# A change to a kernel

A Trainium2 kernel in Tile. Each change is traced through the code before it is run; then its result is given, and at the end why.

## The inputs

From the reference program:

~~~python
D_MODEL = 1024
BATCH = 1
SEQ = 512
DEPTH = 2
GRID_W = 64
CTX_LEN = 256
N_MIXERS = 2
N_HEADS = 16
HEAD_DIM = D_MODEL // N_HEADS
NA_KH = 8
NA_KW = 16
NA_QCB = NA_KW
NA_KCB = 2 * NA_KW
WA_KV_HEADS = 4
WA_GROUPS = N_HEADS // WA_KV_HEADS
WA_WINDOW = 128
WA_BLOCK = 128
D_FF = 2816
FFN_RES = 0.5
ROPE_BASE = 10000.0
N_MOD = 9
ALPHA = (2 * DEPTH) ** 0.25
BETA = (8 * DEPTH) ** -0.25
LN_EPS = 1e-5
NEG_INF = -1e30
N_NA_LAYERS = (DEPTH + 1) // 2
N_WA_LAYERS = DEPTH // 2
kernel_name = "hybrid_natten_swa_macaron_deepnorm"
_drawn_inputs = setup_inputs
def setup_inputs(seed: int = 0) -> dict:
    key = jax.random.key(seed)
    ks = jax.random.split(key, 16)
    f32 = jnp.float32
    dq = N_HEADS * HEAD_DIM
    dkv = WA_KV_HEADS * HEAD_DIM
    def nrm(k, shape, s):
        return jax.random.normal(k, shape, f32) * s
    return {
        "x": nrm(ks[0], (BATCH, SEQ, D_MODEL), 1.0),
        "c": nrm(ks[1], (BATCH, D_MODEL), 1.0),
        "ctx": nrm(ks[2], (BATCH, CTX_LEN, D_MODEL), 1.0),
        "c_ctx": nrm(ks[3], (D_MODEL,), 1.0),
        "w_mod": nrm(ks[4], (DEPTH, D_MODEL, N_MOD * D_MODEL), 0.5 * D_MODEL ** -0.5),
        "b_mod": nrm(ks[5], (DEPTH, N_MOD * D_MODEL), 0.02),
        "ln_g": 1.0 + nrm(ks[6], (DEPTH, 3, D_MODEL), 0.02),
        "ln_b": nrm(ks[7], (DEPTH, 3, D_MODEL), 0.02),
        "ffn_w_in": nrm(ks[8], (DEPTH, 2, D_MODEL, 2 * D_FF), D_MODEL ** -0.5),
        "ffn_w_out": nrm(ks[9], (DEPTH, 2, D_FF, D_MODEL), BETA * D_FF ** -0.5),
        "na_w_qkv": nrm(ks[10], (N_NA_LAYERS, D_MODEL, 3 * dq), D_MODEL ** -0.5),
        "na_w_o": nrm(ks[11], (N_NA_LAYERS, dq, D_MODEL), BETA * dq ** -0.5),
        "na_rpb": nrm(ks[12], (N_NA_LAYERS, N_HEADS, 2 * NA_KH - 1, 2 * NA_KW - 1), 0.1),
        "wa_w_qkv": nrm(ks[13], (N_WA_LAYERS, D_MODEL, dq + 2 * dkv), D_MODEL ** -0.5),
        "wa_w_o": nrm(ks[14], (N_WA_LAYERS, dq, D_MODEL), BETA * dq ** -0.5),
        "wa_sinks": nrm(ks[15], (N_WA_LAYERS, N_HEADS), 0.5),
    }
def setup_inputs(seed=0):
    import zlib
    import numpy as np
    out = dict(_drawn_inputs(seed))
    spreads = {}
    factors = {'ctx': 165.672, 'b_mod': 8.0, 'na_rpb': 58.878, 'wa_sinks': 178.929, 'c_ctx': 3.771}
    for name, (base, spread) in spreads.items():
        noise = np.random.default_rng([zlib.crc32(name.encode()), seed]).standard_normal(out[name].shape)
        drawn = base * np.exp(spread * noise) if base else spread * noise
        out[name] = __import__('jax').numpy.asarray(drawn.astype(out[name].dtype))
    for name, factor in factors.items():
        out[name] = (out[name] * factor).astype(out[name].dtype)
    return out
~~~

## The kernel

This version passes the check below. Parts that the changes do not touch are left out, as marked.

~~~python
import math
from contextlib import ExitStack
import concourse.bass as bass
import concourse.tile as tile
from concourse import mybir
from concourse._compat import with_exitstack
F32 = mybir.dt.float32
F32R = mybir.dt.float32r
BF16 = mybir.dt.bfloat16
I32 = mybir.dt.int32
AF = mybir.ActivationFunctionType
ALU = mybir.AluOpType
AX = mybir.AxisListType
PSUM = bass.MemoryType.PSUM
DRAM = bass.MemoryType.DRAM
P = 128
D = 1024
DT = D // P
NL = 512
NC = 256
NT = NL + NC
FF = 2816
NF = FF // P
NCH = NF // 2
EPS = 1e-5
ALPHA = 4.0 ** 0.25
BIG = 1e30
NH = 16
SLABS = 12
# ... lines 30 to 33 left out
def hybrid_kernel(ctx: ExitStack, tc: tile.TileContext, h0, cc, crow, wmod, wmodt, bmod, lnp, wst,
                  rpbp, nmask, sinks, ropec, rmat, ident, wmask, out):
    nc = tc.nc
    cp = ctx.enter_context(tc.tile_pool(name="cp", bufs=1))
    rp = ctx.enter_context(tc.tile_pool(name="rp", bufs=1))
    wp = ctx.enter_context(tc.tile_pool(name="wp", bufs=1))
    tp = ctx.enter_context(tc.tile_pool(name="tp", bufs=1))
    pp = ctx.enter_context(tc.tile_pool(name="pp", bufs=1, space=PSUM))
    dp = ctx.enter_context(tc.tile_pool(name="dp", bufs=1, space=DRAM))
    banks = {"mm": 2, "s": 2, "c": 2, "t": 1, "o": 1}
    def bank(tag, nm):
        return pp.tile([P, 512], F32, tag=tag, name=nm, bufs=banks[tag])
    def t2(nm, tag="t2"):
        return tp.tile([P, 512], F32, tag=tag, name=nm, bufs={"t2": 6, "ln": 2, "sl": 2}[tag])
# ... lines 48 to 53 left out
    bmod_sb = cp.tile([P, 2, 72], F32, name="bmod_sb")
    nc.scalar.dma_start(bmod_sb[:], bmod[:])
    lnp_sb = cp.tile([P, 2, 6, DT], F32, name="lnp_sb")
# ... lines 57 to 59 left out
    onesd = cp.tile([P, P], F32, name="onesd")
# ... lines 61 to 63 left out
    mod = [cp.tile([P, 72, 2], F32, name=f"mod{i}") for i in range(2)]
# ... lines 65 to 68 left out
    zspare = rp.tile([P, NL], F32, name="zspare")
    uh = [rp.tile([P, NT], F32R, name=f"uh{d}") for d in range(DT)]
    ul = [rp.tile([P, NT], F32R, name=f"ul{d}") for d in range(DT)]
    def zt(d, c0, c1):
        return zl[d][:, c0:c1] if c1 <= NL else z[d][:, c0:c1]
# ... lines 74 to 77 left out
        raw = wp.tile([P, 512], F32, tag="wr", name=f"wr{nm}", bufs=RAWS)
# ... lines 79 to 82 left out
    def split_w(hi, lo, src, mem=None, eng=nc.gpsimd):
# ... lines 84 to 89 left out
    ph, phase_of = {}, [None, ExitStack()]
    def phase(x):
        if phase_of[0] != x:
# ... lines 93 to 95 left out
            ph[x] = phase_of[1].enter_context(tc.tile_pool(name=f"ph{x}", bufs=1, reuse_waits="tile"))
    def wunit(slabs=False, again=None, adding=False):
# ... lines 98 to 101 left out
        for q in range(4):
# ... lines 103 to 105 left out
            if slabs:
                hi, lo = [ph["S"].tile([P, 512], F32R, tag="slab", name=f"w{x}{nm}", bufs=SLABS) for x in "hl"]
            else:
                hi, lo = ring_pair(nm)
            split_w(hi, lo, raw, mem if adding else None)
            hs.append(hi)
            ls.append(lo)
        return hs, ls
    def kw(w, k, c0, c1):
# ... lines 115 to 124 stand in the diff
            mm3(ps, kw(w, kk, m0, m0 + P), [t[kk][:, c0:c1] for t in (uh, ul)], k == 0, k == DT - 1)
    def gemv(layer, ch, pieces, tag):
        nm = f"{layer}_{ch}"
        ps = bank(tag, f"gm{nm}")
# ... lines 129 to 144 left out
    def gemv_bg(layer, ch):
        pieces = []
        for q in range(8):
            t = t2(f"wm{layer}_{ch}_{q}").rearrange("p (a b) -> p a b", a=1)
            nc.sync.dma_start(t[:], wmod[ch, q // 4, :, q % 4:q % 4 + 1, :])
# ... lines 150 to 183 stand in the diff
        while bg and pace[1] >= 1:
            pace[1] -= 1
            if next(bg[0][1], "end") == "end":
                bg.pop(0)
    def mvec(layer, m):
        return mod[layer][:, m * 8:m * 8 + 8, :]
    def derive(layer, ln, mlayer, m, q=None):
        nm = f"{layer}_{ln}_{mlayer}_{m}_{q}"
        sl = slice(0, DT) if q is None else slice(q * 2, q * 2 + 2)
        n = sl.stop - sl.start
        sc = cp.tile([P, n, 2], F32, name=f"sc{nm}")
        nc.vector.tensor_scalar(out=sc[:], in0=mvec(mlayer, m + 1)[:, sl, :], scalar1=1.0, scalar2=None, op0=ALU.add)
        if ln is None:
            return sc, mvec(mlayer, m)[:, sl, :], None, None
        bi = cp.tile([P, n, 2], F32, name=f"bi{nm}")
        g = lnp_sb[:, 0, layer * 3 + ln, :]
        b = lnp_sb[:, 1, layer * 3 + ln, :]
        nc.vector.tensor_tensor(out=bi[:], in0=sc[:], in1=b[:, :, None].broadcast_to([P, DT, 2]), op=ALU.mult)
        nc.vector.tensor_tensor(out=bi[:], in0=bi[:], in1=mvec(mlayer, m), op=ALU.add)
        nc.vector.tensor_tensor(out=sc[:], in0=sc[:], in1=g[:, :, None].broadcast_to([P, DT, 2]), op=ALU.mult)
        ag = cp.tile([P, DT], F32, name=f"ag{nm}")
        ab = cp.tile([P, DT], F32, name=f"ab{nm}")
        nc.vector.tensor_scalar(out=ag[:], in0=g, scalar1=ALPHA, scalar2=None, op0=ALU.mult)
        nc.vector.tensor_scalar(out=ab[:], in0=b, scalar1=ALPHA, scalar2=None, op0=ALU.mult)
        return sc, bi, ag, ab
    def gate(layer, m, w):
        gt = cp.tile([P, DT, 2], F32, name=f"gt{layer}_{m}")
        nc.vector.tensor_scalar(out=gt[:], in0=mvec(layer, m), scalar1=w, scalar2=None, op0=ALU.mult)
        return gt
# ... lines 213 to 216 left out
    def mod_out(nm, d, c0, c1, st, prm, rm=False, dd=None):
# ... lines 218 to 220 left out
        zs = zt(d, c0, c1)
        s1, s2 = sc[:, dd, st:st + 1], bi[:, dd, st:st + 1]
# ... lines 223 to 225 left out
            uf = gp.tile([P, 256], F32, tag="gs", name=f"uf{nm}_{d}", bufs=6)
# ... lines 227 to 230 left out
        uo, uv, lo, zv = uh[d][:, c0:c1], uf[:, :n], ul[d][:, c0:c1], zs
# ... lines 232 to 238 left out
        return hi, nc.vector.tensor_tensor(out=lo, in0=uv, in1=uo.bitcast(F32), op=ALU.subtract)
    def keep(d, c0, c1, prm, rm=False):
        zs = zt(d, c0, c1)
        if rm:
            room = zspare[:] if d == 0 else z[d - 1][:, 0:NL]
            nc.gpsimd.tensor_scalar(out=rowm(room), in0=rows(zs), scalar1=prm[2][:, d:d + 1], scalar2=prm[3][:, d:d + 1],
                                    op0=ALU.mult, op1=ALU.add)
            zl[d] = room
        elif prm[2] is None:
            nc.gpsimd.tensor_scalar(out=zs, in0=zs, scalar1=ALPHA, scalar2=0.0, op0=ALU.mult, op1=ALU.add)
        else:
            nc.gpsimd.tensor_scalar(out=zs, in0=zs, scalar1=prm[2][:, d:d + 1], scalar2=prm[3][:, d:d + 1],
                                    op0=ALU.mult, op1=ALU.add)
    def behind(x, y):
# ... lines 253 to 261 stand in the diff
        nc.vector.tensor_scalar(out=y.bitcast(I32), in0=ve.bitcast(I32), scalar1=-0.5, scalar2=float(0x5F3759DF),
                                op0=ALU.mult, op1=ALU.add)
        for _ in range(3):
            nc.vector.tensor_tensor(out=t, in0=ve, in1=y, op=ALU.mult)
            nc.vector.scalar_tensor_tensor(out=t, in0=t, scalar=-0.5, in1=y, op0=ALU.mult, op1=ALU.mult)
            last_rstd[0] = nc.vector.scalar_tensor_tensor(out=y, in0=t, scalar=1.5, in1=y, op0=ALU.add, op1=ALU.mult)
# ... lines 268 to 274 stand in the diff
        a = src(0, accs[0])
        for d in range(1, split):
            add(nc.gpsimd, accs[0], a, src(d, None))
            a = accs[0]
        a = src(split, part)
        for d in range(split + 1, DT):
            if d == DT - 1:
                add(nc.vector, part, a, accs[0])
            add(nc.vector, accs[1] if d == DT - 1 else part, a, src(d, None))
            a = part
        return accs[1]
    def spread(nm, y, n, tag):
# ... lines 287 to 292 stand in the diff
        nj = n // P
        pm = bank(tags[0], f"pm{nm}")[:, :n]
        for d in range(DT):
            nc.tensor.matmul(pm, onesd[:], zt(d, c0, c1), start=d == 0, stop=d == DT - 1)
        pv = bank(tags[1], f"pv{nm}")
        nc.tensor.matmul(pv[:, :nj], idn[:], zero[:, :nj], start=True, stop=False)
        for d in range(DT):
            zs = center(d, c0, c1, pm)
            sq = t2(f"sq{nm}_{d}", "ln")[:, :n]
# ... lines 302 to 305 left out
        ve = tp.tile([P, 4], F32, tag="ve", name=f"ve{nm}", bufs=2)[:, :nj]
        nc.vector.tensor_scalar(out=ve, in0=pv[:, :nj], scalar1=EPS, scalar2=None, op0=ALU.add)
        pr, _ = spread(nm, rstd(nm, ve, nj), n, tags[2])
        def norm(d):
            return nc.vector.tensor_tensor(out=zt(d, c0, c1), in0=zt(d, c0, c1), in1=pr, op=ALU.mult)
        return norm
    prev_ln, kept = [None], []
# ... lines 313 to 341 stand in the diff
            if d >= 2:
                behind(x, done[d - 2][0])
# ... lines 344 to 353 stand in the diff
    def ffn(nm, groups, gt, mid, post, units=(), opened={}, head=None, apart=None):
        units = list(units)
        head = head or groups
        def unit(slabs=False):
            return units.pop(0) if units else wunit(slabs)
        def av(w, f, g, gh, gl, ps=None, k0=0):
            c0, c1, st = g
            n = c1 - c0
            if ps:
                pa, pv = ps
# ... lines 364 to 371 stand in the diff
            nc.scalar.copy(gh[:, c0:c1], pv[:, :n])
            nc.vector.tensor_tensor(out=gl[:, c0:c1], in0=pv[:, :n], in1=gh[:, c0:c1].bitcast(F32), op=ALU.subtract)
        turn = [0]
# ... lines 375 to 389 stand in the diff
            return t[:, 0:nb * 256].rearrange("p (a s b) -> p s a b", s=2, b=P)[:, h]
# ... lines 391 to 405 stand in the diff
            op(nc.vector, x1, x1, (ul[j], 1), ALU.add)
            op(nc.vector, x1, x1, (ul[j], 0), ALU.subtract)
# ... lines 408 to 432 stand in the diff
            for j in range(4):
                for x, t in enumerate((uh, ul)):
                    nc.sync.dma_start(half(t[j], 1).bitcast(F32), saved[x, j].rearrange("p (a b) -> p a b", b=P))
# ... lines 436 to 454 left out
        def seven(un, u, gh, gl):
# ... lines 456 to 463 left out
            def op(out, x, y, o=ALU.add):
                last[0] = nc.vector.tensor_tensor(out=out, in0=x, in1=y, op=o)
# ... lines 466 to 470 left out
            va, vb = [ph["T"].tile([P, 384], F32, tag=f"y{i}", name=f"y{i}{un}", bufs=2 - i)[:, 0:n2] for i in range(2)]
# ... lines 472 to 489 left out
            op(x, va, x, ALU.subtract)
            finish(x, sa, 0)
            tick()
# ... lines 493 to 501 stand in the diff
            if not r and 0 < ci < NCH - 2:
                phase("T")
                pace[0] = each * weight[ci] / (4 if ci < s0 else 14)
# ... lines 505 to 511 stand in the diff
                    w = wunit(again=u, adding=True)
                    if ci == NCH - 3:
# ... lines 514 to 516 left out
                for i in range(2):
                    seven(f"{nm}_{ci}_{i}", wpos[0] + i, *gs[i])
                    while i == 0 and late_downs:
                        late_downs.pop()()
                late_downs.append(lagging)
# ... lines 522 to 535 stand in the diff
            cn = f"r{ci[1]}" if r else f"{ci}"
            gs = [[gp.tile([P, NT], F32R, tag="gs", name=f"g{x}{nm}_{cn}_{i}", bufs=6) for x in "hl"] for i in range(2)]
# ... lines 538 to 549 stand in the diff
                dn(b)
                post(1)
# ... lines 552 to 554 left out
            elif ci == NCH - 1:
                avs((a, 0), (a, 1))
                dn(a)
                avs((b, 0), (b, 1))
# ... lines 559 to 569 stand in the diff
                dn(a)
                dn(b)
# ... lines 572 to 575 left out
    def wo_pairs(nm, w, os, groups, gt, tags, base=0):
        for c0, c1, st in groups:
            for d in range(DT):
                pd = bank(tags[d % len(tags)], f"po{nm}_{c0}_{d}")[:, :c1 - c0]
# ... lines 580 to 585 stand in the diff
        if evq[0] % 2:
            nc.scalar.copy(out, in_)
        else:
            nc.vector.tensor_copy(out, in_)
    def slab(nm):
        return ph["S"].tile([P, NT], F32R, tag="slab", name=nm, bufs=SLABS)
    LOW, HIGH = slice(0, 64), slice(64, 128)
    def stack_q(q0, q1, c0, c1, src, scale):
        for q, hi, lo in ((q0, LOW, HIGH), (q1, HIGH, LOW)):
# ... lines 595 to 606 left out
    def v_tiles(nm, w, js=range(NT // P), tags=("mm",)):
        res = []
        for j in js:
# ... lines 610 to 615 stand in the diff
        return res
    def vtile(nm):
        return ph["S"].tile([P, 256], F32, tag="v", name=nm, bufs=9)
    def transpose(nm, p, order, tags):
        trq[0] += 1
        pt = bank(tags[trq[0] % len(tags)], f"tp{nm}")
        for j, s in enumerate(order):
            nc.tensor.transpose(pt[:, j * P:(j + 1) * P], p[:, s * P:(s + 1) * P], idn[:])
        n = len(order) * P
        evac(p[:, :n], pt[:, :n])
        return p
# ... lines 627 to 633 stand in the diff
    def scale_p(p, r):
        nc.gpsimd.tensor_scalar(out=p, in0=p, scalar1=r, scalar2=0.0, op0=ALU.mult, op1=ALU.add)
    def small(tag, nm):
        return tp.tile([P, 2], F32, tag=tag, name=nm, bufs=4)
# ... lines 638 to 644 left out
    def bias_tables():
        for r in range(8):
            behind(nc.sync.dma_start(xd[:, r], rpbp[:, :, 7 - r:15 - r]), loaded[0])
# ... lines 648 to 654 stand in the diff
            qk = [[slab(f"n{x}{qd}_{pr}") for x in ("q0", "q1", "k0", "k1", "l0", "l1")] for pr in range(2)]
            def half(pr, c0, c1, again=None):
                if ws[pr] is None or again is not None:
                    ws[pr] = wunit(again=again)
                sl = qk[pr]
# ... lines 660 to 671 stand in the diff
                vt = v_tiles(f"n{qd}", wv, range(4), ("mm", "c"))
                half(0, NL, NT, i0)
                half(1, NL, NT, i0 + 1)
                vt += v_tiles(f"n{qd}", wv, range(4, 6), ("mm", "c"))
# ... lines 676 to 689 left out
        def lat(qd, pr, st, oh, ol, cbs=range(4)):
# ... lines 691 to 695 left out
                nb = gp.tile([P, 3, 256], F32, tag="gs", name=f"nb{hh}_{cbs[0]}", bufs=6)
# ... lines 697 to 705 left out
            for cb in cbs:
                pts = []
                qc = slice(cb * P, (cb + 1) * P)
                for h in range(2):
# ... lines 710 to 716 left out
                    nc.vector.tensor_tensor_reduce(out=ps[:, 0:256], in0=ps[:, 0:256], in1=nbs[h][:, (0, 1, 1, 2)[cb], :],
                                                   scale=1.0, scalar=BIG, op0=ALU.add, op1=ALU.min, accum_out=m[:, 1:2])
# ... lines 719 to 722 left out
                    scale_p(p[:], l[:, 0:1])
                    pts.append(transpose(nm, p, range(4), ("t", "c")))
# ... lines 725 to 730 stand in the diff
            qk, vt, mx = st
            sl = qk[pr]
# ... lines 733 to 755 left out
            return [[gp.tile([P, NT], F32R, tag="gs", name=f"o{x}{qd}_{pr}", bufs=6) for x in "hl"] for pr in range(2)]
        st = proj(0)
        for qd in range(3):
            os = o_tiles(qd)
# ... lines 760 to 762 left out
            st = proj(qd + 1)
            if qd < 2:
                wo_pairs(f"n{qd}", wunit(), os, g2, gt, ("c", "mm"))
# ... lines 766 to 775 stand in the diff
            cself(3, pr, st, *room[2][pr])
        lat3(0, 0)
# ... lines 778 to 781 left out
        wo3(0)
        lat3(1, 0)
# ... lines 784 to 796 stand in the diff
            nc.sync.dma_start(t[:], ropec[:, i, :])
            rc.append(t)
# ... lines 799 to 801 left out
        def rope(nm, ps, scale):
# ... lines 803 to 808 left out
            nc.gpsimd.tensor_tensor(out=qe[:], in0=qe[:], in1=rc[0][:], op=ALU.mult)
            nc.vector.tensor_tensor(out=sn[:], in0=qe[:], in1=sn[:], op=ALU.add)
# ... lines 811 to 822 stand in the diff
            qs = []
# ... lines 824 to 829 stand in the diff
            return qs
        qs = proj(0)
        for i in range(2):
            ps = bank("mm", f"wkc{i}")
# ... lines 834 to 840 stand in the diff
            po = bank("o", f"wo{s}_{bs[0]}")
            def sink(h):
                return nsink[:, hd + 4 * h:hd + 4 * h + 1]
            for b in bs:
# ... lines 845 to 849 left out
                split = nw + NC > 512
# ... lines 851 to 884 left out
                for h in range(2):
# ... lines 886 to 889 left out
                    else:
                        nc.vector.tensor_tensor(out=lh, in0=lh, in1=le[:, h:h + 1], op=ALU.add)
                    nc.vector.reciprocal(lh, lh)
# ... lines 893 to 902 stand in the diff
                    return t[:, (kp * 2 + h) * 64:(kp * 2 + h + 1) * 64]
# ... lines 904 to 909 stand in the diff
            return [[gp.tile([P, NT], F32R, tag="gs", name=f"wo{x}{u}_{i}", bufs=6) for x in "hl"] for i in range(2)]
        for u in range(3):
            os = o_tiles(u)
            for i in range(2):
                attn(u * 2 + i, qs[i], *[t[:, 0:NL] for t in os[i]])
            qs = proj(u + 1)
            wo_pairs(f"w{u}", wunit(), os, [(0, NL, 0)], gt, ("mm",))
        os = o_tiles(3)
# ... lines 918 to 927 stand in the diff
    first, opened = [], []
    def open_av():
# ... lines 930 to 933 left out
        for (c0, c1, _), ps in zip(g2, opened[f]):
# ... lines 935 to 938 left out
    with tc.tile_pool(name="pre", bufs=1) as fp:
# ... lines 940 to 962 left out
        step_av(3, 0)
        step_av(3, 1)
# ... lines 965 to 1012 stand in the diff
    return w.reshape(DT, P, 256).transpose(1, 0, 2).reshape(P, 2048)
def _r_unit(w):
# ... lines 1015 to 1034 left out
        for ci in range(NCH):
# ... lines 1036 to 1040 left out
    wq = na_w_qkv[0]
    for qd in range(4):
        for pr in range(2):
# ... lines 1044 to 1051 left out
    wq = wa_w_qkv[0]
# ... lines 1053 to 1069 left out
    for v, cb in enumerate((0, 1, 3)):
# ... lines 1071 to 1080 left out
    rm = np.zeros((P, P), f)
# ... lines 1082 to 1097 left out
def kernel(**inputs):
# ... lines 1099 to 1106 left out
    for name in _NAMES:
        a = _np.ascontiguousarray(lay[name])
        arrays[f"in_{name}_dram"] = a
        args.append(nc.dram_tensor(f"in_{name}_dram", a.shape, _mybir.dt.from_np(a.dtype), kind="ExternalInput").ap())
    args.append(nc.dram_tensor("out_0_dram", (P, DT, NL), F32, kind="ExternalOutput").ap())
# ... lines 1112 to 1115 left out
~~~

## The check

Each version is built for the chip and then run in the instruction-level simulator with its race detector on. The run must end, and the outputs must be finite and agree with the reference within bounds. A version can fail by a data race, a semaphore race, a deadlock, NaN or inf, wrong values, a read of memory that it has not written, or a refusal by the build. The simulator fills memory that was never written with NaN and refuses most reads of bytes that still belong to an earlier tile. Tile gives a tile its slot at its first write; tiles of one tag take their slots in the order in which the code first writes them, while other ready work may be reordered; a deadlock over slots is found when the kernel is built.

## Change 1, to the kernel above

~~~diff
--- before.py
+++ after.py
@@ -115,10 +115,14 @@
         return [t[k // 2][:, k % 2 * 256 + c0:k % 2 * 256 + c1] for t in w]
     def rw(w, i, c0, c1):
         return [t[c0 // 256][:, i * 256 + c0 % 256:i * 256 + c0 % 256 + c1 - c0] for t in w]
+    last_pe, agenda = [None], {}
+    def at(point):
+        for f in agenda.pop(point, ()):
+            f()
     def mm3(ps, a, b, first, last):
         nc.tensor.matmul(ps, a[0], b[0], start=first, stop=False)
         nc.tensor.matmul(ps, a[0], b[1], start=False, stop=False)
-        nc.tensor.matmul(ps, a[1], b[0], start=False, stop=last)
+        last_pe[0] = nc.tensor.matmul(ps, a[1], b[0], start=False, stop=last)
     def mmk(ps, w, m0, c0, c1, k0=0):
         for k in range(DT):
             kk = (k + k0) % DT
@@ -150,34 +154,41 @@
             pieces.append(t)
         gemv(layer, ch, pieces, "o")
     bg, last, last_exp, wtq = [], [None], [None], [0]
-    def gemv_dve(layer, t0, t1, streams=(0, 1)):
-        acc = tp.tile([P, 48, 2, 2], F32, tag="gacc", name=f"ga{layer}_{t0}", bufs=1)[:, 0:t1 - t0]
-        def products(t, half, cb):
+    def gemv_dve(layer, *ranges):
+        def products(t, half, cb, out):
             wtq[0] += 1
-            w = zspare if wtq[0] % 3 == 0 else ph["T"].tile([P, 512], F32, tag="wt", name=f"wt{layer}_{t}_{half}", bufs=2)
+            nm = f"wt{layer}_{t}_{half}"
+            if phase_of[0] != "T":
+                w = t2(nm)
+            else:
+                w = zspare if wtq[0] % 3 == 0 else ph["T"].tile([P, 512], F32, tag="wt", name=nm, bufs=2)
             nc.sync.dma_start(w[:], wmodt[layer, t, half])
-            for st in streams:
+            for st in sorted(out):
                 junk = t2(f"jk{layer}_{t}_{half}_{st}", "ln")
                 x = nc.vector.tensor_tensor_reduce(out=junk[:], in0=w[:], in1=cb[st], scale=1.0, scalar=0.0,
-                                                   op0=ALU.mult, op1=ALU.add, accum_out=acc[:, t - t0, half, st:st + 1])
+                                                   op0=ALU.mult, op1=ALU.add, accum_out=out[st])
                 behind(x, last[0])
                 yield
         def steps():
-            for half in range(2):
-                cb = {}
-                for st in streams:
-                    nm = f"cb{layer}_{t0}_{half}_{st}"
-                    t = t2(nm, "ln")
-                    nc.sync.dma_start(t[:], crow[st, half:half + 1, :].broadcast_to([P, 512]))
-                    cb[st] = bank("ot"[st], nm)[:]
-                    behind(nc.scalar.activation(cb[st], t[:], AF.Silu), last_exp[0])
-                for t in range(t0, t1):
-                    yield from products(t, half, cb)
-            n = len(streams)
-            nc.vector.tensor_tensor(out=acc[:, :, 0, 0:n], in0=acc[:, :, 0, 0:n], in1=acc[:, :, 1, 0:n], op=ALU.add)
-            nc.vector.tensor_tensor(out=mod[layer][:, t0:t1, 0:n], in0=acc[:, :, 0, 0:n],
-                                    in1=bmod_sb[:, layer, t0:t1, None].broadcast_to([P, t1 - t0, n]), op=ALU.add)
-        bg.append((2 * len(streams) * (t1 - t0), steps()))
+            cb, now = {}, None
+            for i, (t0, t1, streams) in enumerate(ranges):
+                acc = tp.tile([P, 48, 2, 2], F32, tag="gacc", name=f"ga{layer}_{t0}", bufs=1)[:, 0:t1 - t0]
+                for half in ((0, 1), (1, 0))[i % 2]:
+                    if half != now:
+                        now, cb = half, {}
+                        for st in streams:
+                            nm = f"cb{layer}_{t0}_{half}_{st}"
+                            t = t2(nm, "ln")
+                            nc.sync.dma_start(t[:], crow[st, half:half + 1, :].broadcast_to([P, 512]))
+                            cb[st] = bank("ot"[st], nm)[:]
+                            behind(nc.scalar.activation(cb[st], t[:], AF.Silu), last_exp[0])
+                    for t in range(t0, t1):
+                        yield from products(t, half, cb, {st: acc[:, t - t0, half, st:st + 1] for st in streams})
+                n = len(streams)
+                nc.vector.tensor_tensor(out=acc[:, :, 0, 0:n], in0=acc[:, :, 0, 0:n], in1=acc[:, :, 1, 0:n], op=ALU.add)
+                nc.vector.tensor_tensor(out=mod[layer][:, t0:t1, 0:n], in0=acc[:, :, 0, 0:n],
+                                        in1=bmod_sb[:, layer, t0:t1, None].broadcast_to([P, t1 - t0, n]), op=ALU.add)
+        bg.append((sum(2 * len(st) * (t1 - t0) for t0, t1, st in ranges), steps()))
     pace = [0.0, 0.0]
     def tick():
         pace[1] += pace[0]
@@ -253,9 +264,9 @@
         if y is not None and x.ins.engine == y.ins.engine:
             tc.add_manual_dep(x.ins, y.ins.name, mybir.DependencyInfo(
                 mybir.DependencyClass.NoSync, mybir.DependencyReason.DATA), reason="order")
-    last_rstd = [None]
+    last_rstd, hold = [None], [None]
     def add(eng, out, a, b):
-        behind(eng.tensor_tensor(out=out, in0=a, in1=b, op=ALU.add), last_rstd[0])
+        behind(eng.tensor_tensor(out=out, in0=a, in1=b, op=ALU.add), hold[0])
     def rstd(nm, ve, n, room=None):
         y, t = [tp.tile([P, 4], F32, tag=x, name=f"{x}{nm}", bufs=2)[:, :n] for x in "yt"]
         t = t if room is None else room
@@ -268,7 +279,7 @@
         return y
     def center(d, c0, c1, pm):
         zs = zt(d, c0, c1)
-        behind(nc.vector.tensor_tensor(out=zs, in0=zs, in1=pm, op=ALU.subtract), last_rstd[0])
+        behind(nc.vector.tensor_tensor(out=zs, in0=zs, in1=pm, op=ALU.subtract), hold[0])
         return zs
     def total(nm, n, src, split, part):
         accs = [t2(f"{nm}_{i}")[:, :n] for i in range(2)]
@@ -287,6 +298,7 @@
         pr = bank(tag, f"pr{nm}")
         for j in range(n // P):
             x = nc.tensor.matmul(pr[:, j * P:(j + 1) * P], y[:, j:j + 1].broadcast_to([P, P]), idn[:], start=True, stop=True)
+            behind(x, last_pe[0])
         return pr[:, :n], x
     def layer_norm_pe(nm, c0, c1, tags):
         n = c1 - c0
@@ -313,29 +325,35 @@
     def layer_norm(nm, c0, c1, tag):
         n = c1 - c0
         nj = n // P
-        bk = bank(tag, f"pm{nm}")
-        pm = bk[:, 0:n]
-        part = bk[:, 256:256 + n] if n <= 256 else bank("t", f"pp{nm}")[:]
-        acc = total(f"as{nm}", n, lambda d, acc: zt(d, c0, c1), 4, part)
-        nc.tensor.matmul(pm, onesd[:], acc, start=True, stop=True)
-        def square(d, acc):
-            zs = center(d, c0, c1, pm)
-            sq = acc if acc is not None else t2(f"sq{nm}_{d}", "ln")[:, :n]
-            nc.scalar.activation(sq, zs, AF.Square)
-            return sq
-        acc = total(f"aq{nm}", n, square, 3, part)
-        pv = bank(tag, f"pv{nm}")
-        for j in range(nj):
-            x = nc.tensor.matmul(pv[:, j:j + 1], acc[:, j * P:(j + 1) * P], onesd[:, 0:1], start=True, stop=True)
-            behind(x, prev_ln[0])
-        ve = pv[:, 8:8 + nj]
-        nc.vector.tensor_scalar(out=ve, in0=pv[:, :nj], scalar1=EPS, scalar2=None, op0=ALU.add)
-        pr, prev_ln[0] = spread(nm, rstd(nm, ve, nj, pv[:, 16:16 + nj]), n, tag)
+        v = {}
+        def sums():
+            v["bk"] = bk = bank(tag, f"pm{nm}")
+            v["part"] = bk[:, 256:256 + n] if n <= 256 else bank("t", f"pp{nm}")[:]
+            v["acc"] = total(f"as{nm}", n, lambda d, acc: zt(d, c0, c1), 4, v["part"])
+        def centers():
+            pm = v["bk"][:, 0:n]
+            behind(nc.tensor.matmul(pm, onesd[:], v["acc"], start=True, stop=True), last_pe[0])
+            def square(d, acc):
+                zs = center(d, c0, c1, pm)
+                sq = acc if acc is not None else t2(f"sq{nm}_{d}", "ln")[:, :n]
+                nc.scalar.activation(sq, zs, AF.Square)
+                return sq
+            v["acc"] = total(f"aq{nm}", n, square, 3, v["part"])
+        def variance():
+            pv = bank(tag, f"pv{nm}")
+            for j in range(nj):
+                x = nc.tensor.matmul(pv[:, j:j + 1], v["acc"][:, j * P:(j + 1) * P], onesd[:, 0:1], start=True, stop=True)
+                behind(x, prev_ln[0])
+                behind(x, last_pe[0])
+            ve = pv[:, 8:8 + nj]
+            nc.vector.tensor_scalar(out=ve, in0=pv[:, :nj], scalar1=EPS, scalar2=None, op0=ALU.add)
+            v["y"] = rstd(nm, ve, nj, pv[:, 16:16 + nj])
+        def spreading():
+            v["pr"], prev_ln[0] = spread(nm, v["y"], n, tag)
         def norm(d):
-            return nc.vector.tensor_tensor(out=zt(d, c0, c1), in0=zt(d, c0, c1), in1=pr, op=ALU.mult)
-        return norm
-    def ln_mod(nm, c0, c1, st, prm, rm, tag):
-        norm = layer_norm(nm, c0, c1, tag)
+            return nc.vector.tensor_tensor(out=zt(d, c0, c1), in0=zt(d, c0, c1), in1=v["pr"], op=ALU.mult)
+        return [sums, centers, variance, spreading], norm
+    def mods(nm, norm, c0, c1, st, prm, rm):
         done = []
         for d in range(DT):
             x = norm(d)
@@ -344,10 +362,6 @@
             if d >= 3:
                 behind(x, done[d - 3][1])
             done.append(mod_out(nm, d, c0, c1, st, prm, rm))
-        kept.append(lambda: [keep(d, c0, c1, prm, rm) for d in range(DT)])
-    def flush():
-        while kept:
-            kept.pop(0)()
     def accumulate(pd, d, c0, c1, st, gt):
         last[0] = nc.vector.scalar_tensor_tensor(out=zt(d, c0, c1), in0=pd, scalar=gt[:, d, st:st + 1], in1=zt(d, c0, c1),
                                        op0=ALU.mult, op1=ALU.add)
@@ -364,8 +378,10 @@
             else:
                 pa = bank("mm", f"pa{nm}_{f}_{c0}")
                 mmk(pa[:, :n], w, 0, c0, c1, k0)
+                at(f"pa{nm}_{f}_{c0}")
                 pv = bank("c", f"pv{nm}_{f}_{c0}")
                 mmk(pv[:, :n], w, P, c0, c1, k0)
+                at(f"pv{nm}_{f}_{c0}")
             sl = t2(f"sl{nm}_{f}_{c0}", "sl")
             nc.scalar.activation(sl[:, :n], pa[:, :n], AF.Silu)
             last[0] = nc.vector.tensor_tensor(out=pv[:, :n], in0=pv[:, :n], in1=sl[:, :n], op=ALU.mult)
@@ -375,15 +391,18 @@
         def next_bank(nm):
             turn[0] += 1
             return bank(("mm", "s", "c")[turn[0] % 3], nm)
-        def down(w, ci, gs, g, spread):
+        def down(w, ci, gs, g, spread, tags="sst"):
             c0, c1, st = g
             for d in range(DT):
                 pn = f"pd{nm}_{ci}_{c0}_{d}"
-                pd = (next_bank(pn) if spread else bank("sst"[d % 3], pn))[:, :c1 - c0]
+                pd = (next_bank(pn) if spread else bank(tags[d % 3], pn))[:, :c1 - c0]
                 for i in range(2):
                     mm3(pd, rw(w, i, d * P, (d + 1) * P), [t[:, c0:c1] for t in gs[i]], i == 0, i == 1)
                 accumulate(pd, d, c0, c1, st, gts[0])
-        gts = []
+                at(pn)
+                if thin[0]:
+                    tick()
+        gts, thin = [], [False]
         nb = groups[-1][1] // 256
         n2 = nb * P
         def half(t, h):
@@ -391,15 +410,18 @@
         def as_half(t):
             return t.rearrange("p (a b) -> p a b", b=P)
         ts = [[[None, None] for _ in range(4)] for _ in range(3)]
+        paced = nb == 3
         def op(eng, out, a, b, o):
             a, b = [half(y[0], y[1]).bitcast(F32) if isinstance(y, tuple) else as_half(y) for y in (a, b)]
-            behind(eng.tensor_tensor(out=as_half(out), in0=a, in1=b, op=o), last[0])
+            x = eng.tensor_tensor(out=as_half(out), in0=a, in1=b, op=o)
+            if paced:
+                behind(x, last[0])
         def save(saved):
             for j in range(4):
                 for x, t in enumerate((uh, ul)):
                     nc.sync.dma_start(saved[x, j].rearrange("p (a b) -> p a b", b=P), half(t[j], 1).bitcast(F32))
         def sums(j):
-            x1, x2 = [bank("s", f"x{nm}_{j}_{i}")[:, 0:n2] for i in range(2)]
+            x1, x2 = [bank("s", f"x{nm}_{j}_{i}")[:, 0:n2] if paced else t2(f"x{nm}_{j}_{i}")[:, 0:n2] for i in range(2)]
             x3 = t2(f"x{nm}_{j}_2")[:, 0:n2]
             k = j + 4
             op(nc.vector, x1, (uh[j], 1), (uh[j], 0), ALU.subtract)
@@ -408,25 +430,23 @@
             op(nc.gpsimd, x3, (uh[k], 1), (uh[j], 1), ALU.subtract)
             op(nc.gpsimd, x3, x3, (ul[k], 1), ALU.add)
             op(nc.gpsimd, x3, x3, (ul[j], 1), ALU.subtract)
-            def split(i, x):
+            op(nc.vector, x2, (uh[k], 1), x1, ALU.subtract)
+            op(nc.vector, x2, x2, (ul[k], 1), ALU.add)
+            for i, x in enumerate((x1, x2, x3)):
                 hi, lo = [ph["T"].tile([P, 384], F32R, tag=f"T{i}{j}{y}", name=f"T{nm}_{i}_{j}{y}", bufs=1)[:, 0:n2] for y in "hl"]
                 nc.scalar.copy(hi, x)
-                behind(nc.vector.tensor_tensor(out=lo, in0=x, in1=hi.bitcast(F32), op=ALU.subtract), last[0])
+                y = nc.vector.tensor_tensor(out=lo, in0=x, in1=hi.bitcast(F32), op=ALU.subtract)
+                if paced:
+                    behind(y, last[0])
                 ts[i][j] = [as_half(hi), as_half(lo)]
-            op(nc.vector, x2, (uh[k], 1), x1, ALU.subtract)
-            op(nc.vector, x2, x2, (ul[k], 1), ALU.add)
-            split(0, x1)
-            split(1, x2)
-            split(2, x3)
         def fourth():
             for j in range(4):
-                x = bank("s", f"x{nm}_{j}_3")[:, 0:n2]
+                x = t2(f"x{nm}_{j}_4")[:, 0:n2]
                 k = j + 4
-                ys = [t2(f"x{nm}_{j}_{i}")[:, 0:n2] for i in (4, 5)]
-                for i, t in enumerate((uh, ul)):
-                    nc.gpsimd.tensor_tensor(out=as_half(ys[i]), in0=ts[1][j][i].bitcast(F32), in1=half(t[k], 0).bitcast(F32),
-                                            op=ALU.subtract)
-                nc.vector.tensor_tensor(out=x, in0=ys[0], in1=ys[1], op=ALU.add)
+                for i, (a, b, o) in enumerate(((ts[1][j][0], half(uh[k], 0), ALU.subtract), (ts[1][j][1], half(ul[k], 0), ALU.subtract))):
+                    y = x if i == 0 else t2(f"x{nm}_{j}_5")[:, 0:n2]
+                    nc.gpsimd.tensor_tensor(out=as_half(y), in0=a.bitcast(F32), in1=b.bitcast(F32), op=o)
+                nc.vector.tensor_tensor(out=x, in0=x, in1=y, op=ALU.add)
                 nc.scalar.copy(half(uh[j], 1), as_half(x))
                 nc.vector.tensor_tensor(out=half(ul[j], 1), in0=as_half(x), in1=half(uh[j], 1).bitcast(F32), op=ALU.subtract)
         def restore(saved):
@@ -493,9 +513,9 @@
         if mid is not None:
             mid()
         gts.append(gt())
-        late_downs, js = [], [1, 2, 3]
+        late_downs, js = [], []
         s0 = 3 if opened else 2
-        weight = [0] + [1.3] * (s0 - 2) + [0.7 * (s0 - 2)] + [1.0] * (NCH - 2 - s0)
+        weight = [0] + [1.0] * (s0 - 2) + [0] + [1.0] * (NCH - 2 - s0) + [1.2] * (s0 - 1)
         each = sum(n + 1 for n, _ in bg) / (sum(weight) - 0.1)
         for ci in list(range(NCH)) + [("r", NCH - 2)]:
             r = isinstance(ci, tuple)
@@ -505,7 +525,9 @@
                 if ci == s0 - 1:
                     saved = dp.tile([2, 4, P, n2], F32, name=f"sv{nm}")
                     save(saved)
-                    sums(0)
+                    js = list(range(4))
+                    for _ in range(1 if paced else 4):
+                        sums(js.pop(0))
             if not r and s0 <= ci < NCH - 2:
                 gs = [[gp.tile([P, NT], F32R, tag="gs", name=f"g{x}{nm}_{ci}_{i}", bufs=6) for x in "hl"] for i in range(2)]
                 def lagging(ci=ci, gs=gs, u=wpos[0] + 2):
@@ -522,14 +544,13 @@
                 wpos[0] += 3
                 if ci == NCH - 3:
                     late_downs.pop()()
-                if ci == NCH - 3:
-                    pace[0] = 1
-                    while bg:
-                        tick()
                 continue
             if ci == NCH - 2:
                 phase("S")
             late = ci == NCH - 2
+            thin[0] = bool(bg) and NCH - 2 <= (0 if r else ci) < NCH - 4 + s0
+            if thin[0]:
+                pace[0] = each * 1.2 / 10
             if late:
                 again = wpos[0]
             w = [wunit(again=again + i) if r else unit(i == 2 and (ci == NCH - 1 or ci == 0 and apart is not None)) for i in range(3)]
@@ -538,12 +559,17 @@
             def avs(*todo):
                 for g, i in todo:
                     av(w[i], f"{cn}_{i}", g, *gs[i], opened.get((i, g)) if ci == 0 else None, 4 if late else 0)
-                    if not r and 0 < ci < s0:
+                    if thin[0] or not r and 0 < ci < s0:
                         tick()
                     if not r and ci == s0 - 1 and js:
                         sums(js.pop(0))
             def dn(g):
-                down(w[2], cn, gs, g, not r and 0 < ci < NCH - 2)
+                down(w[2], cn, gs, g, thin[0] or not r and 0 < ci < NCH - 2, "sss" if ci == 0 and apart else "sst")
+                if thin[0] and ci == NCH - 5 + s0:
+                    pace[0] = 1
+                    while bg:
+                        tick()
+                thin[0] = thin[0] and bool(bg)
             a, b = groups
             if r:
                 avs((b, 0), (b, 1))
@@ -559,11 +585,8 @@
                 post(0)
                 dn(b)
             elif ci == 0 and apart:
-                apart()
-                avs((head[0], 0), (head[0], 1))
-                dn(head[0])
-                avs(*[(g, i) for g in head[1:] for i in range(2)])
-                for g in head[1:]:
+                for g in head:
+                    avs((g, 0), (g, 1))
                     dn(g)
             else:
                 avs(*([(g, i) for g in head for i in range(2)] if ci == 0 else [(a, 0), (b, 0), (a, 1), (b, 1)]))
@@ -580,6 +603,7 @@
                 for i in range(2):
                     mm3(pd, rw(w, i, d * P, (d + 1) * P), [t[:, c0 - base:c1 - base] for t in os[i]], i == 0, i == 1)
                 accumulate(pd, d, c0, c1, st, gt)
+                at(f"po{nm}_{c0}_{d}")
     evq, trq = [0], [0]
     def evac(out, in_):
         evq[0] += 1
@@ -610,6 +634,7 @@
             ps = bank(tags[j % len(tags)], f"v{nm}_{j}")
             for k in range(DT):
                 mm3(ps[:, :256], [t[k][:, j * P:(j + 1) * P] for t in (uh, ul)], kw(w, k, 0, 256), k == 0, k == DT - 1)
+            at(f"v{nm}_{j}")
             vt = vtile(f"vt{nm}_{j}")
             evac(vt[:], ps[:, :256])
             res.append(vt)
@@ -627,7 +652,7 @@
     def pv_mm(po, terms):
         for i, t in enumerate(terms):
             for h in range(2):
-                nc.tensor.matmul(po[64 * h:64 * h + 64, :], t[h][0], t[h][1], start=i == 0, stop=i == len(terms) - 1)
+                last_pe[0] = nc.tensor.matmul(po[64 * h:64 * h + 64, :], t[h][0], t[h][1], start=i == 0, stop=i == len(terms) - 1)
     def split_o(oh, ol, po):
         nc.scalar.copy(oh, po)
         nc.vector.tensor_tensor(out=ol, in0=po, in1=oh.bitcast(F32), op=ALU.subtract)
@@ -648,7 +673,7 @@
         for h in range(NH):
             nc.sync.dma_start(yd[h], xd[h].rearrange("r c e -> r (c e)")[:, None, :].broadcast_to([8, 16, RW * 8]))
     KS = [0, 64, 192, 256]
-    def na_mixer(gt, ctx_ln, post):
+    def na_mixer(gt):
         def proj(qd):
             i0 = wpos[0]
             ws = [None, None]
@@ -660,12 +685,13 @@
                 tag = "c" if qd == 0 and pr else "mm"
                 ps = bank(tag, f"pq{qd}_{pr}_{c0}")[:, :c1 - c0]
                 mmk(ps, ws[pr], 0, c0, c1)
+                at(f"pq{qd}_{pr}_{c0}")
                 stack_q(*sl[0:2], c0, c1, ps, -0.125)
                 ps = bank(tag, f"pk{qd}_{pr}_{c0}")[:, :c1 - c0]
                 mmk(ps, ws[pr], P, c0, c1)
+                at(f"pk{qd}_{pr}_{c0}")
                 stack_k(*sl[2:6], c0, c1, ps)
             if qd == 0:
-                ctx_ln()
                 half(0, 0, NL)
                 half(1, 0, NL)
                 wv = wunit()
@@ -725,6 +751,7 @@
                 tl = (vt[0:2], mx[0:2], mx[1:3], vt[2:4])[cb] + vt[4:6]
                 pv_mm(po[:, qc], [[(vcols(t, pr, h), pts[h][:, j * P:(j + 1) * P]) for h in range(2)]
                                   for j, t in enumerate(tl)])
+                at(f"o{qd}_{pr}_{cb}")
             c = slice(cbs[0] * P, (cbs[-1] + 1) * P)
             split_o(oh, ol, po[:, c])
         def cself(qd, pr, st, oh, ol):
@@ -766,10 +793,11 @@
         w2, w3 = wunit(), wunit()
         pieces = [t[:, NL:NT] for t in uh + ul]
         room = [[pieces[i * 4 + pr * 2:i * 4 + pr * 2 + 2] for pr in range(2)] for i in range(3)]
+        room[1] = [[t[d][:, 256:512] for t in (uh, ul)] for d in range(2)]
         def wo2(i):
-            wo_pairs(f"n2_{i}", w2, os, g3[i:i + 1], gt, ("c", "mm"))
+            wo_pairs(f"n2_{i}", w2, os, g3[i:i + 1], gt, ("c", "mm") if i == 0 else ("c",))
         def wo3(i):
-            wo_pairs(f"n3_{i}", w3, room[i], g3[i:i + 1], gt, ("c", "mm"), g3[i][0])
+            wo_pairs(f"n3_{i}", w3, room[i], g3[i:i + 1], gt, ("c", "mm") if i == 0 else ("c", "s"), g3[i][0])
         def lat3(i, pr):
             lat(3, pr, st, *room[i][pr], range(2 * i, 2 * i + 2))
         def c3(pr):
@@ -784,13 +812,12 @@
         wo2(1)
         wo2(2)
         lat3(1, 1)
-        post(0)
         wo3(2)
         wo3(1)
     mkb = cp.tile([P, 2, P], BF16, name="mkb")
     idb = cp.tile([P, P], BF16, name="idb")
     nc.vector.tensor_copy(idb[:], idn[:])
-    def wa_mixer(gt, ctx_ln, post):
+    def wa_mixer(gt):
         rc = []
         for i in range(2):
             t = gp.tile([P, NL], F32, tag="gs", name=f"rc{i}", bufs=6)
@@ -811,12 +838,12 @@
             return sn
         iv = wpos[0]
         vt = v_tiles("w", wunit(), range(4), ("mm", "c"))
-        ctx_ln()
         w = wunit()
         ks = [[slab(f"wk{x}_{i}") for x in ("0", "1", "l0", "l1")] for i in range(2)]
         for i in range(2):
-            ps = bank("mm", f"wk{i}")
+            ps = bank("s", f"wk{i}")
             mmk(ps[:], w, i * P, 0, NL)
+            at(f"wk{i}")
             stack_k(*ks[i], 0, NL, rope(f"k{i}", ps, 1.0))
         def proj(u):
             w = wunit()
@@ -824,6 +851,7 @@
             for i in range(2):
                 ps = bank("mm", f"wq{u}_{i}")
                 mmk(ps[:], w, i * P, 0, NL)
+                at(f"wq{u}_{i}")
                 sl = [slab(f"wq{u}_{i}_{x}") for x in range(2)]
                 stack_q(*sl, 0, NL, rope(f"q{u}_{i}", ps, -0.125), 1.0)
                 qs.append(sl)
@@ -834,7 +862,7 @@
             mmk(ps[:, :NC], w, i * P, NL, NT)
             stack_k(*ks[i], NL, NT, ps[:, :NC])
         vt += v_tiles("w", wunit(again=iv), range(4, 6), ("mm", "c"))
-        def attn(s, q, oh, ol, bs=range(4)):
+        def attn(s, q, oh, ol, bs=range(4), tags=("t", "mm")):
             kp = s // 4
             k = ks[kp]
             hd = kp * 8 + s % 4
@@ -893,10 +921,10 @@
                     scale_p(es[h], lh)
                     if split:
                         scale_p(ec[:, h * 256:(h + 1) * 256], lh)
-                    transpose(f"w{nm}_{h}", es[h], range(es[h].shape[1] // P), ("t", "mm"))
+                    transpose(f"w{nm}_{h}", es[h], range(es[h].shape[1] // P), tags)
                 blocks = [[e[:, j * P:(j + 1) * P] for j in range(e.shape[1] // P)] for e in es]
                 if split:
-                    transpose(f"c{nm}", ec, range(4), ("t", "mm"))
+                    transpose(f"c{nm}", ec, range(4), tags)
                     for h in range(2):
                         blocks[h] += [ec[:, j * P:(j + 1) * P] for j in (2 * h, 2 * h + 1)]
                 def vcols(t, h):
@@ -904,6 +932,7 @@
                 terms = [[(vcols(t, h), blocks[h][j]) for h in range(2)]
                          for j, t in enumerate(vt[k0 // P:k1 // P] + vt[4:6])]
                 pv_mm(po[:, qc], terms)
+                at(f"wo{s}_{b}")
             c = slice(bs[0] * P, (bs[-1] + 1) * P)
             split_o(oh, ol, po[:, c])
         def o_tiles(u):
@@ -918,10 +947,9 @@
         w = wunit()
         for gi, g in enumerate(((0, 256, 0), (256, 512, 0))):
             for i in range(2):
-                attn(6 + i, qs[i], *[t[:, g[0]:g[1]] for t in os[i]], range(2 * gi, 2 * gi + 2))
-                if gi == 1 and i == 1:
-                    post(0)
-            wo_pairs(f"w3_{gi}", w, os, [g], gt, ("mm",) if gi == 0 else ("mm", "s"))
+                attn(6 + i, qs[i], *[t[:, g[0]:g[1]] for t in os[i]], range(2 * gi, 2 * gi + 2),
+                     ("t",) if gi == 1 and i == 1 else ("t", "mm"))
+            wo_pairs(f"w3_{gi}", w, os, [g], gt, ("mm",) if gi == 0 else ("c", "s"))
     g2 = [(0, NL, 0), (NL, NT, 1)]
     g1 = [(0, 256, 0), (256, 512, 0)]
     g3 = g1 + g2[1:]
@@ -965,48 +993,76 @@
     gp = ctx.enter_context(tc.tile_pool(name="gp", bufs=1))
     ctx.callback(lambda: phase_of[1].close())
     cur = {}
-    def lnpost(key, groups, layer, ln, mlayer, m, rm=False, tag="ooo"):
-        def post(gi):
+    def ln(key, gi, g, layer, l, mlayer, m, tag, rm=False, held=True):
+        c0, c1, st = g
+        nm = f"{key}_{gi}"
+        parts, norm = layer_norm(nm, c0, c1, tag)
+        rm = rm and c1 <= NL
+        def part(p):
+            hold[0] = last_rstd[0] if held else None
+            p()
+        def out():
             if key not in cur:
-                cur[key] = derive(layer, ln, mlayer, m)
-            c0, c1, st = groups[gi]
-            ln_mod(f"{key}_{gi}", c0, c1, st, cur[key], rm and c1 <= NL, tag[gi])
-            if gi == len(groups) - 1:
-                flush()
-        return post
+                cur[key] = derive(layer, l, mlayer, m)
+            mods(nm, norm, c0, c1, st, cur[key], rm)
+        def kept():
+            for d in range(DT):
+                keep(d, c0, c1, cur[key], rm)
+        return [lambda p=p: part(p) for p in parts] + [out, kept]
+    def plan(**points):
+        for p, fs in points.items():
+            agenda.setdefault(p, []).extend(fs)
+    fin = []
     def final(gi):
         c0, c1, st = g1[gi]
-        norm = layer_norm_pe("fin_1", c0, c1, ("mm", "s", "mm")) if gi else layer_norm("fin_0", c0, c1, "o")
-        for d in range(DT):
-            norm(d)
-            ot = t2(f"ot{gi}_{d}", "ln" if d < 3 else "t2")[:, :c1 - c0]
-            s1, s2 = lnp_sb[:, 0, 5, d:d + 1], lnp_sb[:, 1, 5, d:d + 1]
-            if gi and d % 2:
-                nc.gpsimd.tensor_scalar(out=ot, in0=zt(d, c0, c1), scalar1=s1, scalar2=s2, op0=ALU.mult, op1=ALU.add)
-            else:
-                nc.scalar.activation(ot, zt(d, c0, c1), AF.Identity, scale=s1, bias=s2)
-            nc.sync.dma_start(out[:, d, c0:c1], ot)
+        def write(norm):
+            for d in range(DT):
+                norm(d)
+                ot = t2(f"ot{gi}_{d}", "ln" if d < 3 else "t2")[:, :c1 - c0]
+                s1, s2 = lnp_sb[:, 0, 5, d:d + 1], lnp_sb[:, 1, 5, d:d + 1]
+                if gi and d % 2:
+                    nc.gpsimd.tensor_scalar(out=ot, in0=zt(d, c0, c1), scalar1=s1, scalar2=s2, op0=ALU.mult, op1=ALU.add)
+                else:
+                    nc.scalar.activation(ot, zt(d, c0, c1), AF.Identity, scale=s1, bias=s2)
+                nc.sync.dma_start(out[:, d, c0:c1], ot)
+        if gi:
+            write(layer_norm_pe("fin_1", c0, c1, ("mm", "s", "mm")))
+        else:
+            parts, norm = layer_norm("fin_0", c0, c1, "o")
+            for p in parts:
+                hold[0] = last_rstd[0]
+                p()
+            write(norm)
     def late_gate():
         for ch in (4, 5):
             gemv_bg(0, ch)
         constants()
-    post0 = lnpost("l0", g2, 0, 0, 0, 3)
-    gemv_dve(0, 24, 72)
-    ffn("0a", g2, lambda: gate(0, 2, 0.5), late_gate, lambda gi: post0(gi) if gi == 0 else None, first,
+    def whole(x, head):
+        return lambda gi: [f() for f in (x[:5] if gi == 0 else head)]
+    l0 = [ln("l0", i, g, 0, 0, 0, 3, "o") for i, g in enumerate(g2)]
+    l1 = [ln("l1", i, g, 0, 1, 0, 6, ("mm", "t", "o")[i], held=False) for i, g in enumerate(g3)]
+    l2 = [ln("l2", i, g, 0, 2, 1, 0, "o") for i, g in enumerate(g2)]
+    l3 = [ln("l3", i, g, 1, 0, 1, 3, "o", True) for i, g in enumerate(g2)]
+    l4 = [ln("l4", i, g, 1, 1, 1, 6, ("mm", "o")[i]) for i, g in enumerate(g1)]
+    gemv_dve(0, (24, 40, (0, 1)), (40, 72, (0, 1)))
+    ffn("0a", g2, lambda: gate(0, 2, 0.5), late_gate, whole(l0[0], l0[1][:1]), first,
         {(f, g): ps for f in range(2) for g, ps in zip(g2, opened[f])})
-    post1 = lnpost("l1", g3, 0, 1, 0, 6, tag="ots")
-    na_mixer(gate(0, 5, 1.0), lambda: post0(1), post1)
-    gemv_dve(1, 0, 24)
-    ffn("0b", g2, lambda: gate(0, 8, 0.5), None, lnpost("l2", g2, 0, 2, 1, 0), head=g3,
-        apart=lambda: [post1(1), post1(2)])
-    gemv_dve(1, 24, 40)
-    gemv_dve(1, 40, 72, (0,))
-    post3 = lnpost("l3", g2, 1, 0, 1, 3, True)
-    ffn("1a", g2, lambda: gate(1, 2, 0.5), None, lambda gi: post3(gi) if gi == 0 else None)
-    post4 = lnpost("l4", g1, 1, 1, 1, 6, tag="to")
-    wa_mixer(gate(1, 5, 1.0), lambda: post3(1), post4)
-    ffn("1b", g1, lambda: gate(1, 8, 0.5), None, final,
-        apart=lambda: post4(1))
+    plan(pq0_0_0=l0[1][1:2], pk0_1_0=l0[1][2:3], vn0_1=l0[1][3:5] + l0[0][5:] + l0[1][5:])
+    plan(pon3_0_0_7=l1[0][:1], o3_0_2=l1[0][1:2], pon2_1_256_7=l1[0][2:3], pon2_2_512_7=l1[0][3:4], o3_1_3=l1[0][4:],
+         pon3_2_512_7=l1[2][:1], pon3_1_256_5=l1[2][1:2], pon3_1_256_7=l1[1][:1])
+    na_mixer(gate(0, 5, 1.0))
+    gemv_dve(1, (0, 24, (0, 1)))
+    plan(pv0b_0_0_0=l1[1][1:2], pv0b_0_1_0=l1[2][2:3], pd0b_0_0_4=l1[2][3:], pd0b_0_0_7=l1[1][2:3], pa0b_0_0_512=l1[1][3:])
+    ffn("0b", g2, lambda: gate(0, 8, 0.5), None, whole(l2[0], l2[1][:1]), head=[g3[0], g3[2], g3[1]], apart=True)
+    gemv_dve(1, (24, 40, (0, 1)), (40, 72, (0,)))
+    plan(pa1a_0_0_0=l2[0][5:], pa1a_0_1_0=l2[1][1:2], pd1a_0_0_1=l2[1][2:3], pd1a_0_0_4=l2[1][3:])
+    ffn("1a", g2, lambda: gate(1, 2, 0.5), None, whole(l3[0], l3[1][:1]), apart=True)
+    plan(vw_3=l3[1][1:2], wk1=l3[1][2:3], wq0_0=l3[1][3:5] + l3[0][5:] + l3[1][5:])
+    plan(wo6_3=l4[0][:1], wo7_2=l4[0][1:2], pow3_1_256_2=l4[0][2:3], pow3_1_256_6=l4[0][3:5], pow3_1_256_7=l4[1][:1])
+    wa_mixer(gate(1, 5, 1.0))
+    plan(pa1b_0_0_0=l4[0][5:], pv1b_0_0_0=l4[1][1:2], pd1b_0_0_3=l4[1][2:3], pd1b_0_0_7=l4[1][3:])
+    ffn("1b", g1, lambda: gate(1, 8, 0.5), None, final, apart=True)
+    assert not agenda, list(agenda)
 def _tokens(a):
     return a.T.reshape(DT, P, -1).transpose(1, 0, 2)
 def _k_unit(w):
~~~

### Trace

1. The hunks in order.
 - `last_pe`, `agenda`, `at` are added; `mm3` records its last matmul.
 - `gemv_dve` takes several ranges, keeps `cb` in banks "o" and "t", and takes its weights from `t2` outside phase T.
 - `hold` replaces `last_rstd` as the ordering anchor of `add` and `center`.
 - `spread` is put behind `last_pe`. `layer_norm` becomes four closures; `mods` replaces `ln_mod`, and `flush` goes.
 - In `ffn`: `at` points, `down` tags "sst"/"sss", `thin`, `paced`, new scratch in `sums`/`fourth`, new `weight`, the old drain at `ci == NCH - 3` removed, a new drain inside `dn`.
 - Mixers: `at` points, `room[1]` moved to columns 256:512 of `uh`/`ul`, other bank tags.
 - Driver: `ln`, `plan`, merged `gemv_dve` calls, and `assert not agenda`.

2. Does every `plan` key get met? For the attention projections, `at(f"pq{qd}_{pr}_{c0}")` gives `pq0_0_0`, and `v_tiles("n0")` gives `vn0_1`. `wo3(0)` gives `pon3_0_0_7`, `wo2(1)` gives `pon2_1_256_7`, and `wo2(2)` gives `pon2_2_512_7`. In `ffn`, `cn` is "0" and `f` is "0_0" or "0_1", so `pv0b_0_1_0`, `pd0b_0_0_4` and `pa0b_0_0_512` exist. `wk1`, `wq0_0`, `wo6_3` and `pow3_1_256_2` exist too. The names close.

3. Does `room[1]` collide with the early LN output? `l1[0][4:]` at `o3_1_3` writes `uh[d][:, 0:256]`; `room[1]` is `uh[0..1]`, `ul[0..1]` columns 256:512, read by `wo3(1)`. `l1[1]` writes those columns only at `pa0b_0_0_512`, later in the code, and Tile orders that write after the read. The last projection read of them is in `st = proj(qd + 1)` with qd = 2. This closes.

4. Is the head order of 0b sound? `head=[g3[0], g3[2], g3[1]]` runs c0 = 0, 512, 256. Columns 512:768 are produced at `pd0b_0_0_4` by `l1[2][3:]`, before `pa0b_0_0_512`. Columns 256:512 are produced at `pa0b_0_0_512`, before the third group. The `kept` scaling precedes each group's `accumulate`. While `l1[1]` holds bank "t" and `l1[2]` holds "o", chunk 0 uses "mm", "c" and "sss", and no tick occurs at `ci == 0`. This closes.

5. Where is `bg` emptied? The old loop at `ci == NCH - 3` drained everything before chunk 9. The new drain is `if thin[0] and ci == NCH - 5 + s0`. NF = 22, NCH = 11. The thin range is `NCH - 2 <= ci < NCH - 4 + s0`.
 - 0a: `opened` is set, s0 = 3. The range is 9 <= ci < 10, so chunk 9 is thin; the drain test is ci == 9. It is met in `dn(a)` of chunk 9, so 0a drains.
 - 0b: `opened={}`, s0 = 2. The range is 9 <= ci < 9, which is empty. `thin[0]` is always False. The drain test would be ci == 8, also under `thin[0]`. No drain exists.

6. Do the ordinary ticks finish the work in 0b anyway? `gemv_dve(1, (0, 24, (0, 1)))` gives n = 2·2·24 = 96, so 97 `next` calls are needed, the last one running the final adds into `mod[1]`. `weight` = [0] + [] + [0] + 7 × 1.0 + 1 × 1.2, sum 8.2, and `each` = 97 / 8.1 = 11.98.
 - ci = 1: weight 0, pace 0, no steps.
 - ci = 2, a middle trip such as 5, and the last, 8: pace 11.98 / 14 = 0.855 per tick. The divisor says 14 ticks a chunk; most ticks inside `seven` are left out. Seven chunks give 98 ticks, about 83 steps.
 - Even 16 ticks a chunk would give 95.8, still short of 97.
 - ci = 9, 10 and r: the tick in `avs` requires `thin[0] or not r and 0 < ci < s0`, which is false, and the one in `down` requires `thin[0]`.
 So the generator stays suspended at about step 83 of 96. Steps 1 to 48 are half 0, so it is inside half 1, with `cb[0]` in bank "o" and `cb[1]` in bank "t" both still to be read.

7. What do the suspended readers hold? `banks` gives "t": 1 and "o": 1. Tile releases a tile after all its accessors. The remaining `tensor_tensor_reduce` instructions with `in1=cb[st]` are emitted only when ticks resume, in ffn 1a from ci = 2 (its weights are 0 at ci = 1). Each carries `behind(x, last[0])`, a same-engine Vector edge to an instruction of ffn 1a.

8. Who needs those banks before then? In 0b chunk 9, `dn(a)` calls `down` with spread False, and the tags are "sst": `bank(tags[d % 3], pn)` for d = 2 takes "t". Its first matmul must wait for `cb[1]` to be released. That release waits for a reader behind `last[0]` of 1a. That 1a instruction needs `uh`/`ul` from `l2`, which needs `z` after the `accumulate` of 0b's chunk 9, which reads the product in bank "t". The chain is closed. `l2[0]` sums with tag "o" makes a second such cycle through `cb[0]`. Reordering ready work cannot open either one.

9. Could another drain intervene between the two? `post(0)` runs `l2[0][:5]` with no tick, and `gemv_dve(1, (24, 40, ...), ...)` only appends to `bg`. None is printed.

10. The same omission is a value fault too. `derive(0, 2, 1, 0)` reads `mod[1]` columns 0:16 and `gate(1, 2, 0.5)` reads 16:24 before the final adds that write them. Whether lines 65 to 68 clear `mod` is not printed, so this would be stale constants or a read of memory that it has not written.

11. Other places, briefly. In 1a the leftover and the new work total about 143 calls against roughly 195 steps, so it would empty. In 1b `bg` is empty and `paced` is False, so the missing `behind` only frees ordering. `fourth` reuses `x` as its own input on Vector elementwise with identical patterns, which is legal.

12. Weighing: the value fault of step 10 needs a run to show, while the slot cycle of step 8 exists on every schedule and is met at scheduling. The forecast is that the build finds a deadlock over the single "t" bank (or "o") in ffn 0b.

Verdict before the run: it deadlocks (chance of passing: 3 in 100).

### Result

The version deadlocked.

~~~text
DeadlockException: Deadlock detected!
Tile pd0b_9_0_2_16492 (needed by I-16493, InstMatmult from kernel.py::123) is waiting for a slot of tag 't' of pool 'pp' (bufs=1); all of that tag's slots are held by cb1_0_1_1_14691.
Tile pd0b_10_0_3_16750 (needed by I-16751, InstMatmult from kernel.py::123) is waiting for a slot of tag 's' of pool 'pp' (bufs=2); all of that tag's slots are held by pd0b_10_0_0_16726, pd0b_10_0_1_16734.
Tile gh0b_10_1_16614 (needed by I-16724, InstTensorCopy from kernel.py::388) is waiting for a slot of tag 'gs' of pool 'gp' (bufs=6); all of that tag's slots are held by gh0b_10_0_16612, gh0b_9_0_16362, gh0b_9_1_16364, gl0b_10_0_16613, gl0b_9_0_16363, gl0b_9_1_16365.
Tile wh77_2b_17118 (needed by I-17120, InstTensorCopy from kernel.py::84) is waiting for a slot of tag 'wh' of pool 'wp' (bufs=8); all of that tag's slots are held by wh76_0b_17082, wh76_1b_17088, wh76_2b_17094, wh76_3b_17100, wh77_0b_17106, wh77_1b_17112, wh78_1_16346, wh78_2_16352.
Tile pv0b_r9_0_512_17181 (needed by I-17182, InstMatmult from kernel.py::123) is waiting for a slot of tag 'c' of pool 'pp' (bufs=2); all of that tag's slots are held by pv0b_10_1_0_16696, pv0b_10_1_512_16870.
Tile wr78_3b_17146 (needed by I-17147, InstDMACopy from kernel.py::79) is waiting for a slot of tag 'wr' of pool 'wp' (bufs=5); all of that tag's slots are held by wr77_2b_17116, wr77_3b_17122, wr78_0b_17128, wr78_1b_17134, wr78_2b_17140.
If the tiles on a line above must be live at the same time, raise bufs= for their tag or give some of them another tag.
  line 1168, in kernel: with _tile.TileContext(nc, schedule_with_timeline_sim=True) as tc:
~~~

## Trying a fix

Steps 5 to 8 found it: with s0 = 2, `thin` and its drain never act, so `cb1_0_1_1_14691` keeps the only "t" slot that `pd0b_9_0_2_16492` needs. The repair must drain by chunk 9 for either s0; 1a has the same slip.

~~~diff
--- before.py
+++ after.py
@@ -549,5 +549,5 @@
                 phase("S")
             late = ci == NCH - 2
-            thin[0] = bool(bg) and NCH - 2 <= (0 if r else ci) < NCH - 4 + s0
+            thin[0] = bool(bg) and not r and late
             if thin[0]:
                 pace[0] = each * 1.2 / 10
@@ -566,5 +566,5 @@
             def dn(g):
                 down(w[2], cn, gs, g, thin[0] or not r and 0 < ci < NCH - 2, "sss" if ci == 0 and apart else "sst")
-                if thin[0] and ci == NCH - 5 + s0:
+                if thin[0] and late:
                     pace[0] = 1
                     while bg:
~~~

Chunk 9 becomes thin in 0b and 1a. Its downs then avoid "t", and the generator ends in `dn(a)`, before `post(0)`. 0a keeps its present schedule. In 0b about 84 of 97 calls precede chunk 9; ten ticks add 14.4 and the loop takes any rest. The risks are a product suspended across the change to phase S, the small leftover in `pace[1]`, and a fault in the later phases that this one hid. Chance of passing: 77 in 100.

The patched version passed the check.

The pass confirms that draining in chunk 9 removes the deadlock in 0b; the patched version was not run on a chip, and neither hunk was run alone. The patch cures the fault. "The repair must drain by chunk 9 for either s0" is too strong: with s0 = 3, `weight` also pays for chunk 10, and its `dn(a)` precedes `post(0)`. So a drain in chunk 10 would also come before `post(0)` in 0a, by the code alone. Change 1 as printed already drained 0a in chunk 9, and the patch leaves that as it was. The forecast's 84 calls rest on left-out ticks in `seven`.

## Why change 1 failed

The deciding rule comes from the stated slot behaviour and the message: a slot stays held until all its tile's accessors are done, and a later tile of that tag waits while all of that tag's slots are held. Before the change, the drain at `ci == NCH - 3` traced every reader before chunk 9 asked for tag "t". The patched drain restores that order in `dn(a)`, whose downs use only "mm", "s" and "c".

On a chip. The build stops while the instructions are being ordered, so no program exists and nothing reaches a chip.

The trace in hindsight. The trace's verdict was right. Step 5 decided it, by putting s0 = 2 into both bounds, and steps 6 to 8 carried it to the "t" bank.

Step 6's 83 steps rest on the divisor 14, since most ticks in `seven` are left out; the message confirms only that half 1 was unfinished. The second cycle through tag "o" in step 8 was not shown by a run: no "o" tile is listed.

The value fault of step 10 was not run either. The patched version lacks it, because its drain in chunk 9 finishes `mod[1]` before `derive` and `gate` read it. The pass also bears out steps 2, 3 and 4, and step 11's points on 1b and `fourth`, for the simulator. Step 11's count of leftover work in 1a is not run, since the patched version leaves none.

To carry over. When a change moves the drain of suspended background work under a computed range, evaluate the range and the drain test for every caller's parameters. If one range is empty, check which single-slot tiles the unfinished work still holds and who asks for that tag next.
